# A change to a kernel

A Trainium2 kernel in raw Bass. Each change is traced through the code before it is run; then its result is given, and at the end why.

## The inputs

From the reference program:

~~~python
D_MODEL = 1024
BATCH = 1
SEQ = 256
DEPTH = 2
N_MIXERS = 2
N_META = 16
GDN_HEADS = 8
GDN_HEAD_DIM = 128
GDN_WIDTH = GDN_HEADS * GDN_HEAD_DIM
GDN_CONV = 4
CHUNK = 64
META_PAD = (-N_META) % CHUNK
SC_WIDTH = D_MODEL
SC_CONV = 3
D_FF = 2816
FFN_CONV = 3
N_LAYERS_A = (DEPTH + 1) // 2
N_LAYERS_B = DEPTH // 2
ALPHA = (2.0 * DEPTH) ** 0.25
BETA_INIT = (8.0 * DEPTH) ** -0.25
LN_EPS = 1e-5
RMS_EPS = 1e-6
L2_EPS = 1e-6
DEPTH_2 = 1
FOURIER_GROUPS = 4
FOURIER_WIDTH = D_MODEL // 2
FOURIER_GROUP_DIM = FOURIER_WIDTH // FOURIER_GROUPS
MLA_HEADS = 8
QK_NOPE_DIM = 64
QK_ROPE_DIM = 32
V_HEAD_DIM = (D_MODEL // 2) // MLA_HEADS
Q_LORA_RANK = 384
KV_LORA_RANK = 256
Q_BLOCK = 128
ROPE_THETA = 10000.0
NORM_EPS = 1e-6
N_ADA = 9
W_IN_COLS = FOURIER_WIDTH + Q_LORA_RANK + KV_LORA_RANK + QK_ROPE_DIM + 2 * D_MODEL
SPLIT_1 = FOURIER_WIDTH
SPLIT_2 = SPLIT_1 + Q_LORA_RANK
SPLIT_3 = SPLIT_2 + KV_LORA_RANK
SPLIT_4 = SPLIT_3 + QK_ROPE_DIM
_drawn_inputs = setup_inputs
def setup_inputs(seed=0):
    out = dict(first_inputs(seed))
    for name, value in second_inputs(seed + 1).items():
        if name != "x":
            out[name + "_2"] = value
    return out
def setup_inputs(seed=0):
    import zlib
    import numpy as np
    out = dict(_drawn_inputs(seed))
    spreads = {}
    factors = {'a_norm': 8.0,
     'ada_b_2': 4.644,
     'ffn1_norm_2': 8.0,
     'mix_norm_2': 8.0,
     'q_norm_2': 8.0,
     'w_q_up_2': 8.0,
     'kv_norm_2': 8.0,
     'w_kv_up_2': 4.573,
     'w_mla_out_2': 4.599,
     'ffn2_norm_2': 64.0,
     'final_norm_2': 8.847}
    for name, (base, spread) in spreads.items():
        noise = np.random.default_rng([zlib.crc32(name.encode()), seed]).standard_normal(out[name].shape)
        drawn = base * np.exp(spread * noise) if base else spread * noise
        out[name] = __import__('jax').numpy.asarray(drawn.astype(out[name].dtype))
    for name, factor in factors.items():
        out[name] = (out[name] * factor).astype(out[name].dtype)
    return out
~~~

## The kernel

This version passes the check below. Parts that the changes do not touch are left out, as marked.

~~~python
from contextlib import ExitStack
import numpy as np
import concourse.bass as bass
from concourse import mybir
F32 = mybir.dt.float32
F32R = mybir.dt.float32r
I32 = mybir.dt.int32
ALU = mybir.AluOpType
ACT = mybir.ActivationFunctionType
AX = mybir.AxisListType
P = 128
D = 1024
KT = D // P
SEQ = 256
META = 16
TOK = SEQ + META
D_FF = 2816
FT = D_FF // P
HEADS = 8
# ... lines 20 to 23 left out
LN_EPS, RMS_EPS, L2_EPS, NORM_EPS = 1e-5, 1e-6, 1e-6, 1e-6
SM_SCALE = 96 ** -0.5
# ... lines 26 to 32 left out
SLOTS = 4
# ... lines 34 to 38 left out
        self.name, self.first, self.units, self.blocks = name, first, units, blocks
def plan():
    first, out = 0, []
    for name, units, blocks in [
        ("a_in", 32, KT), ("a_out", 8, KT), ("up0", 2 * FT, KT), ("down0", 16, SLOT_BLOCKS),
        ("b_cx", 16, KT), ("b_gate", 8, KT), ("b_out", 8, KT), ("up1", 2 * FT, KT), ("down1", 16, SLOT_BLOCKS),
        ("up2", 2 * FT, KT), ("down2", 16, SLOT_BLOCKS), ("mix", 48, KT),
        ("up3", 2 * FT, KT), ("down3", 16, SLOT_BLOCKS),
    ]:
        out.append(Phase(name, first, units, blocks))
        first += units
    return out
PHASES = plan()
PH = {p.name: p for p in PHASES}
UNITS = PHASES[-1].first + PHASES[-1].units
BLOCKS_AFTER = {p.name: q.blocks for p, q in zip(PHASES, PHASES[1:])}
ADA_OPS = 9 * KT
# ... lines 56 to 61 stand in the diff
RHS_AT = {"x": 0, "gdn": 8, "ln0": 16, "ln1": 24, "ln2": 32, "rms0": 40, "rms1": 48, "rms2": 56}
C_IDENT, C_MEAN, C_ONES, C_CAUSAL, C_CAUSAL_META, C_SAME_META, C_LEVEL = range(7)
C_PAIR = C_LEVEL
N_CONST = C_LEVEL + LEVELS
_at = 0
def _place(n):
# ... lines 68 to 70 left out
V_ACONV = _place(24 * 4)
# ... lines 72 to 86 left out
def build(nc, io):
    ctx = ExitStack()
    with ctx:
        sem = lambda name: ctx.enter_context(nc.semaphore(name))
        base = (nc.sbuf_base + 63) // 32 * 32
        spot = [base]
        def at(name, shape, dt, offset):
            return nc.alloc_sbuf_tensor_at(name, shape, dt, offset=offset)
# ... lines 95 to 101 left out
        hf = new("hf", [P, KT, TOK])
        xb_at = spot[0]
        xb = new("xb", [P, KT, TOK])
        hhi = new("hhi", [P, KT, TOK], F32R)
        hlo_at = spot[0]
        hlo = new("hlo", [P, KT, TOK], F32R)
        sqb = at("sqb", [P, KT, TOK], F32, hlo_at)
        arena = spot[0]
        ahi = new("ahi", [P, FT, N_F0], F32R)
        alo = new("alo", [P, FT, N_F0], F32R)
        acc = new("acc", [P, 9, D])
        ring_at = spot[0]
        ring = new("ring", [P, 2, D])
        tb = new("tb", [P, 2, TOK])
        ab = new("ab", [P, 2, TOK])
        sb = new("sb", [P, 2, TOK])
        cm = new("cm", [P, N_CONST, P])
        vec = new("vec", [P, N_VEC])
        small = new("small", [P, 512])
# ... lines 121 to 123 left out
        spot[0] = arena
# ... lines 125 to 141 left out
        spot[0] = arena
# ... lines 143 to 149 left out
        qt = new("qt", [P, HEADS, SEQ])
        kt_ = new("kt", [P, HEADS, SEQ])
        vt = new("vt", [P, 2, 512])
        pf = new("pf", [P, 2, 4, SEQ])
        rot = at("rot", [P, HEADS, SEQ], F32, ring_at)
# ... lines 155 to 161 stand in the diff
        pr = at("pr", [P, 2, 2, SEQ], F32, ring_at)
        pt = at("pt", [P, 2, 2, SEQ], F32, ring_at + 4 * SEQ * 4)
        outb = at("outb", [P, KT, SEQ], F32, arena)
        cs = at("cs", [P, 2, SEQ], F32, small_end)
        pos = at("pos", [P, SEQ], I32, small_end)
        ps = [ctx.enter_context(nc.psum_tensor(f"ps{i}", [P, 512], F32)) for i in range(8)]
        raw_loaded = [sem(f"raw_loaded{s}") for s in range(SLOTS)]
        hi_split = sem("hi_split")
        lo_split = sem("lo_split")
        unit_done = sem("unit_done")
        tiles_read = sem("tiles_read")
        ld_x, ld_small, ld_cm, ld_ada = sem("ld_x"), sem("ld_small"), sem("ld_cm"), [sem("ld_ada0"), sem("ld_ada1")]
        ada_done = sem("ada_done")
        rhs_hi, rhs_ready = sem("rhs_hi"), sem("rhs_ready")
        a_tap, a_conv, a_act = sem("a_tap"), sem("a_conv"), sem("a_act")
        f_tap, f_conv, f_gate, hid_hi, hid_ready = sem("f_tap"), sem("f_conv"), sem("f_gate"), sem("hid_hi"), sem("hid_ready")
        mean_mm, xc_ready, sq_ready, var_mm, y_ready, hf_ready = (sem(n) for n in ("mean_mm", "xc_ready", "sq_ready", "var_mm", "y_ready", "hf_ready"))
        sum_ready, guess_ready, eps_ready = sem("sum_ready"), sem("guess_ready"), sem("eps_ready")
        dve_step, act_step = sem("dve_step"), sem("act_step")
        out_done = sem("out_done")
        sums = sb[:, 1, :]
# ... lines 183 to 186 left out
        mm_ab, ab_ready, mm_gate, g_dve, g_act, gl_ready, mm_cum = (sem(n) for n in ("mm_ab", "ab_ready", "mm_gate", "g_dve", "g_act", "gl_ready", "mm_cum"))
        sq_gdn, mm_norm, cols_ready, d_diff, d_exp, m_ready = (sem(n) for n in ("sq_gdn", "mm_norm", "cols_ready", "d_diff", "d_exp", "m_ready"))
        mm_gb, mm_cb, mm_tr, tr_read, mm_x, x_ready, mm_y, tu_ready, gu0_ready, mm_t0 = (sem(n) for n in ("mm_gb", "mm_cb", "mm_tr", "tr_read", "mm_x", "x_ready", "mm_y", "tu_ready", "gu0_ready", "mm_t0"))
        mm_v0, v0_read, vm_ready, mm_s0, mm_o0, s_ready = (sem(n) for n in ("mm_v0", "v0_read", "vm_ready", "mm_s0", "mm_o0", "s_ready"))
        mm_ks, r_ready, mm_vn, vn_ready, mm_ds, mm_o, o_read, og_ready = (sem(n) for n in ("mm_ks", "r_ready", "mm_vn", "vn_ready", "mm_ds", "mm_o", "o_read", "og_ready"))
# ... lines 192 to 198 stand in the diff
        def wide(x):
            return x[:].rearrange("p a n -> p (a n)")[:, 0:2 * SEQ]
        def col(i):
            return vec[:, bass.ds(i, 1)]
        def eps_of(eps):
            c = 316 + (eps == RMS_EPS)
            return small[:, c:c + 1]
        def ln_shift(i):
# ... lines 207 to 212 stand in the diff
            return lambda m: small[:, 3 * KT * i + m:3 * KT * i + m + 1]
        def blocks_at(kind, b0, n):
            at_ = kind * MB * P + b0 * P
            return kvq[:, at_:at_ + n * P] if b0 < MB else kvqm[:, kind * P:(kind + 1) * P]
        def S_(i):
            return small[:, i * NBLK:(i + 1) * NBLK]
        def split_hi(act, t, s, blocks):
            if not blocks:
                return
            act.wait_ge(raw_loaded[s], t * 16 + 16)
            if not isinstance(t, int) or t:
                act.wait_ge(unit_done, t * SLOTS + (s + 1 - SLOTS))
            nc.scalar.activation(whi[:, s, 0:blocks * P], raw[:, s, 0:blocks * P], ACT.Copy).then_inc(hi_split, 1)
        def split_lo(dve, t, s, blocks):
            if not blocks:
                return
            dve.wait_ge(hi_split, t * SLOTS + (s + 1))
            nc.vector.tensor_tensor(wlo[:, s, 0:blocks * P], raw[:, s, 0:blocks * P],
                                    whi[:, s, 0:blocks * P], ALU.subtract).then_inc(lo_split, 1)
        def steps(eng, phase, body):
            t0, n = phase.first // SLOTS, phase.units // SLOTS
            after = BLOCKS_AFTER.get(phase.name, 0)
            whole = n if after == phase.blocks else n - 1
            with eng.Fori(0, whole) as i:
                body(i + t0, i, phase.blocks)
            if whole < n:
                body(n - 1 + t0, n - 1, after)
# ... lines 240 to 252 left out
        def _(sp):
            sp.dma_start(vec[:], io["vec"]).then_inc(ld_small, 16)
            sp.dma_start(pos[64:96, :], io["pos"]).then_inc(ld_small, 16)
            sp.dma_start(wab[:], io["w_ab"]).then_inc(ld_small, 16)
            for k in range(KT):
                sp.dma_start(hf[:, k, :], io["x"][:, k, :]).then_inc(ld_x, 16)
            def load(p, t, i):
                for s in range(SLOTS):
                    if not isinstance(t, int) or t:
                        sp.wait_ge(lo_split, t * SLOTS + (s + 1 - SLOTS))
                    sp.dma_start(raw[:, s, 0:p.blocks * P], io["w_" + p.name][i * SLOTS + s]).then_inc(raw_loaded[s], 16)
            for p in PHASES:
                t0, n = p.first // SLOTS, p.units // SLOTS
                begin = 0
                if p.first == 0:
                    load(p, 0, 0)
                    sp.dma_start(cm[:], io["cm"]).then_inc(ld_cm, 16)
                    begin = 1
                with sp.Fori(begin, n) as i:
                    load(p, i + t0, i)
            for m in range(KT):
                sp.wait_ge(y_ready, 7 * KT + m + 1)
                sp.dma_start(io["out"][:, m, :], outb[:, m, :]).then_inc(out_done, 16)
            sp.wait_ge(out_done, 16 * KT)
        @block.gpsimd
        def _(pool):
            pool.wait_ge(tiles_read, 4 + PH["up0"].first)
            nc.gpsimd.memset(acc[:], 0.0).then_inc(ada_done, 1)
            for o in range(2):
                pool.dma_start(ring[:, o, :], io["ada_w"][o]).then_inc(ld_ada[o], 16)
            with pool.Fori(1, ADA_OPS // 2) as i:
# ... lines 284 to 286 left out
            pool.wait_ge(tiles_read, SLOTS + PH["mix"].first)
            pool.dma_start(dft[:], io["dft"]).then_inc(ld_dft, 16)
        @block.scalar
        def _(act):
            mine = Steps(act, act_step)
            def rhs_round(version, k, src, n):
                nc.scalar.activation(hhi[:, k, 0:n], src, ACT.Copy).then_inc(rhs_hi, 1)
            act.wait_ge(ang_ready, 1)
            nc.scalar.activation(cs[64:96, 1, :], tb[64:96, 1, 0:SEQ], ACT.Sin)
            nc.scalar.activation(cs[64:96, 0, :], ab[64:96, 1, 0:SEQ], ACT.Sin).then_inc(cs_ready, 1)
# ... lines 297 to 305 left out
            def a_kvq(i, before=True):
                for s in range(SLOTS):
# ... lines 308 to 311 left out
                    nc.scalar.activation(tb[:, s % 2, :], ps[s][:, 0:TOK], ACT.Copy,
                                         scale=col(u * 4 + (V_ACONV + 3))).then_inc(a_tap, 1)
# ... lines 314 to 351 left out
            for g, (b0, n) in enumerate(GROUPS):
                for kind, (dst, scales) in enumerate([(lambda b: ktm[:, b, :], 15), (lambda b: blocks_at(2, b, 1), 2)]):
                    act.wait_ge(mm_tr, 2 * g + kind + 1)
                    for j in range(n):
                        last = nc.scalar.activation(dst(b0 + j), ps[2 * (g % 2) + kind][:, j * P:(j + 1) * P], ACT.Copy,
                                                    scale=S_(scales)[:, b0 + j:b0 + j + 1])
# ... lines 358 to 392 left out
            def act_splits(phase):
                def body(t, i, blocks):
                    for s in range(SLOTS):
                        split_hi(act, t + 1, s, blocks)
                steps(act, phase, body)
            def act_hidden(name, n, taps=None):
                def body(t, i, blocks):
                    for p in range(2):
                        s0, s1 = 2 * p, 2 * p + 1
                        j = i * 2 + p
                        act.wait_ge(unit_done, t * SLOTS + (s0 + 1))
                        if taps is not None:
                            c = j + CONV_AT[name]
                            nc.scalar.activation(tb[:, p, 0:n], ps[s0][:, 0:n], ACT.Copy, scale=col(j * 3 + taps)).then_inc(f_tap, 1)
                            split_hi(act, t + 1, s0, blocks)
                            act.wait_ge(f_conv, c * 2 + 2)
                            nc.scalar.activation(sb[:, p, 0:n], tb[:, p, 0:n], ACT.Silu).then_inc(f_gate, 1)
                        else:
                            nc.scalar.activation(sb[:, p, 0:n], ps[s0][:, 0:n], ACT.Silu).then_inc(f_gate, 1)
                            split_hi(act, t + 1, s0, blocks)
                        split_hi(act, t + 1, s1, blocks)
                        act.wait_ge(tiles_read, t * SLOTS + (SLOTS + s0 + 2))
                        nc.scalar.activation(ahi[:, j, 0:n], ab[:, p, 0:n], ACT.Copy).then_inc(hid_hi, 1)
                steps(act, PH[name], body)
            def act_square(m, n, src):
                nc.scalar.activation(sqb[:, m, 0:n], src[:, m, 0:n], ACT.Square).then_inc(sq_ready, 1)
            def act_norm(i, n, eps, shift, version=None, src=None, ready=None):
                mine(nc.scalar.activation(small[:, 314:315], eps_of(eps), ACT.Ln))
                if src is not None:
                    for m in range(KT):
                        ready(m)
                        act_square(m, n, src)
                act.wait_ge(var_mm, i + 1)
                mine(nc.scalar.activation(tb[:, 0, 0:n], ps[5][:, 0:n], ACT.Ln, bias=eps_of(eps)))
                mine.after()
                nc.scalar.activation(ab[:, 0, 0:n], tb[:, 0, 0:n], ACT.Exp, scale=-0.5).then_inc(guess_ready, 1)
                if version:
                    for m in range(KT):
                        act.wait_ge(y_ready, i * KT + m + 1)
                        nc.scalar.activation(hhi[:, m, 0:n], xb[:, m, 0:n], ACT.Identity, bias=shift(m)).then_inc(rhs_hi, 1)
                if i < 4:
# ... lines 434 to 447 stand in the diff
                        for k in range(2):
                            split_hi(act, t + 1, s + k, blocks)
                        m = j * 2 + s // 2
                        act.wait_ge(tiles_read, t * SLOTS + (SLOTS + s + 2))
                        nc.scalar.activation(sqb[:, m, 0:SEQ], hf[:, m, 0:SEQ], ACT.Square).then_inc(sq_ready, 1)
                steps(act, PH[name], body)
            act.wait_ge(eps_ready, 1)
            nc.scalar.activation(small[:, 300:308], vec[:, V_C:V_C + KT], ACT.Silu).then_inc(c_ready, 1)
            act_splits(PH["a_out"])
# ... lines 457 to 460 left out
            def b_cx(t, i, blocks):
                for p in range(2):
                    act.wait_ge(unit_done, t * SLOTS + (2 * p + 1))
                    act.wait_ge(tiles_read, t * SLOTS + (2 * p + SLOTS))
                    nc.scalar.activation(tb[:, p, 0:N_F0], ps[2 * p][:, 0:N_F0], ACT.Copy).then_inc(f_tap, 1)
                    split_hi(act, t + 1, 2 * p, blocks)
                    split_hi(act, t + 1, 2 * p + 1, blocks)
            def b_gate(t, i, blocks):
                for s in range(SLOTS):
                    split_hi(act, t + 1, s, blocks)
                    act.wait_ge(tiles_read, t * SLOTS + (SLOTS + s + 1))
                    nc.scalar.activation(ahi[:, i * SLOTS + s, 0:N_B], ab[:, s % 2, 0:N_B], ACT.Copy).then_inc(hid_hi, 1)
            steps(act, PH["b_cx"], b_cx)
            steps(act, PH["b_gate"], b_gate)
            act_splits(PH["b_out"])
            act_ln(2, N_B, "ln2")
            act_hidden("up1", N_F1, V_FCONV + FT * 3)
            act_splits(PH["down1"])
            act_ln(3, N_F1)
            MIX = PH["mix"]
            M0 = MIX.first // SLOTS
            def mix_splits(u, k=1):
# ... lines 483 to 490 stand in the diff
                act.wait_ge(unit_done, MIX.first + u + 1)
                b_ = ps[u % SLOTS]
                if u == 0:
                    nc.scalar.activation(krot[64:96, :], b_[64:96, 0:SEQ], ACT.Copy).then_inc(tiles_read, 1)
                elif u < X_UF:
                    nc.scalar.activation(lat[:, u - X_LAT, :], b_[:, 0:SEQ], ACT.Copy).then_inc(tiles_read, 1)
                    act.wait_ge(tiles_read, SLOTS + MIX.first + u + 1)
                    nc.scalar.activation(lsq[:, u - X_LAT, :], lat[:, u - X_LAT, :], ACT.Square).then_inc(ls_sq, 1)
                else:
                    nc.scalar.activation(uf[:, u - X_UF, :], b_[:, 0:SEQ], ACT.Copy).then_inc(tiles_read, 1)
                mix_splits(u)
                if u == X_GA - 2:
                    act.wait_ge(lat_v, 1)
                    nc.scalar.activation(wide(ab), wide(tb), ACT.Abs_reciprocal_sqrt).then_inc(lat_guess, 1)
            for j in range(5):
                act.wait_ge(lat_y, j + 1)
                nc.scalar.activation(lhi[:, j, :], lat[:, j, :], ACT.Copy, scale=col(V_QN + j)).then_inc(lat_hi, 1)
# ... lines 508 to 541 left out
            for h in range(HEADS + 2):
                if h < HEADS:
# ... lines 544 to 546 left out
                    for c in range(2):
                        last = nc.scalar.activation(pr[:, h % 2, c, :], ps[4 + h % 2][:, c * SEQ:(c + 1) * SEQ], ACT.Exp,
                                                    scale=SM_SCALE, bias=small[:, 112 + 2 * h + c:113 + 2 * h + c],
# ... lines 550 to 555 left out
                if 0 <= h - 1 < HEADS:
                    g = h - 1
                    act.wait_ge(t_mm, g + 1)
                    if g >= 2:
                        act.wait_ge(o_mm, g - 1)
                    nc.scalar.activation(pt[:, g % 2, :, :], ps[6 + g % 2][:, :].rearrange("p (c n) -> p c n", n=SEQ), ACT.Copy).then_inc(t_read, 1)
                if h >= 2:
                    g = h - 2
                    half = slice((g % 2) * 64, (g % 2) * 64 + 64)
                    act.wait_ge(o_mm, g + 1)
                    nc.scalar.activation(ohi[half, g // 2, :], ps[6 + g % 2][half, 0:SEQ], ACT.Copy).then_inc(o_hi, 1)
            nc.scalar.activation(gates[:, 12:16, :], gates[:, 12:16, :], ACT.Sigmoid).then_inc(gates_ready, 1)
            for u in range(X_MO, X_OUT):
                mix_splits(u)
                act.wait_ge(tiles_read, SLOTS + MIX.first + u + 1)
                m = 2 * (u - X_MO)
                nc.scalar.activation(hhi[:, m:m + 2, 0:SEQ], xb[:, m:m + 2, 0:SEQ], ACT.Copy).then_inc(y_hi, 1)
            for u in range(X_OUT, MIX.units):
# ... lines 574 to 581 stand in the diff
        def _(dve):
            mine = Steps(dve, dve_step)
            def step(instruction):
                mine(instruction)
                mine.after()
            def rsqrt(out, x, n, tmp):
                step(nc.vector.tensor_scalar(out.bitcast(I32), x.bitcast(I32), -0.5, 1597463007.0, ALU.mult, ALU.add))
# ... lines 589 to 592 left out
            def rhs_rest(version, k, src, n):
                dve.wait_ge(rhs_hi, RHS_AT[version] + k + 1)
                nc.vector.tensor_tensor(hlo[:, k, 0:n], src, hhi[:, k, 0:n], ALU.subtract).then_inc(rhs_ready, 1)
            nc.vector.memset(small[:, 0:1], 0.0).then_inc(tiles_read, SLOTS)
# ... lines 597 to 628 left out
            def conv(u, i, s):
                t_ = tb[:, s % 2, :]
# ... lines 631 to 789 left out
            def dve_residual(name, n, off):
                phase = PH[name]
# ... lines 792 to 795 left out
                def body(t, i, blocks, last=False):
                    for s in range(0, SLOTS, per):
                        m = i * (SLOTS // per) + s // per
                        dve.wait_ge(unit_done, t * SLOTS + (s + per))
                        nc.vector.scalar_tensor_tensor(xb[:, m, 0:n], hf[:, m, off:off + n], ALPHA, ps[s][:, 0:n],
                                                       ALU.mult, ALU.add).then_inc(tiles_read, per)
                        dve.wait_ge(tiles_read, t * SLOTS + (SLOTS + s + per))
                        nc.vector.tensor_tensor(sums[:, 0:n], sums[:, 0:n], xb[:, m, 0:n], ALU.add).then_inc(sum_ready, 1)
                        if not last or s < SLOTS - per:
                            rest(t, i, s, blocks)
                            if name in ADA_AT:
                                for j in range(2):
                                    dve_ada(i * 4 + (ADA_AT[name] + s + j), j)
# ... lines 809 to 814 left out
            def dve_hidden(name, n, taps=None):
                def body(t, i, blocks):
                    for p in range(2):
                        s0, s1 = 2 * p, 2 * p + 1
                        j = i * 2 + p
                        if taps is not None:
                            c = j + CONV_AT[name]
                            dve.wait_ge(f_tap, c + 1)
                            nc.vector.scalar_tensor_tensor(tb[:, p, 0:n], ps[s0][:, 1:n + 1], col(j * 3 + (taps + 1)),
                                                           tb[:, p, 0:n], ALU.mult, ALU.add).then_inc(f_conv, 1)
                            dve.wait_ge(f_conv, c * 2 + 1)
                            nc.vector.scalar_tensor_tensor(tb[:, p, 0:n], ps[s0][:, 2:n + 2], col(j * 3 + (taps + 2)),
                                                           tb[:, p, 0:n], ALU.mult, ALU.add).then_inc(f_conv, 1)
                        split_lo(dve, t + 1, s0, blocks)
                        dve.wait_ge(f_gate, j + (GATE_AT[name] + 1))
                        dve.wait_ge(unit_done, t * SLOTS + (s1 + 1))
                        off = 0 if taps is None else 2
                        nc.vector.tensor_tensor(ab[:, p, 0:n], sb[:, p, 0:n], ps[s1][:, off:off + n], ALU.mult).then_inc(tiles_read, 2)
                        if name in ADA_AT:
                            dve_ada(i * 2 + (ADA_AT[name] + p), p)
                        dve.wait_ge(hid_hi, j + (HID_AT[name] + 1))
                        nc.vector.tensor_tensor(alo[:, j, 0:n], ab[:, p, 0:n], ahi[:, j, 0:n], ALU.subtract).then_inc(hid_ready, 1)
                        split_lo(dve, t + 1, s1, blocks)
                steps(dve, PH[name], body)
            def dve_norm(i, n, src, eps, gain, shift, version=None, dst=None, meanwhile=None):
                if i < 4:
                    dve.wait_ge(mean_mm, i + 1)
                    for m in range(KT):
                        nc.vector.tensor_tensor(xb[:, m, 0:n], xb[:, m, 0:n], ps[4][:, 0:n], ALU.subtract).then_inc(xc_ready, 1)
                if meanwhile:
                    meanwhile()
                dve.wait_ge(guess_ready, i + 1)
                v_, y_, t_ = tb[:, 0, 0:n], ab[:, 0, 0:n], sb[:, 0, 0:n]
                step(nc.vector.tensor_tensor(t_, y_, y_, ALU.mult))
                step(nc.vector.scalar_tensor_tensor(v_, ps[5][:, 0:n], eps, t_, ALU.add, ALU.mult))
                step(nc.vector.scalar_tensor_tensor(y_, v_, 3.0, y_, ALU.subtract, ALU.mult))
                dst = xb if dst is None else dst
                for m in range(KT):
                    nc.vector.scalar_tensor_tensor(dst[:, m, 0:n], src[:, m, 0:n], gain(m), y_, ALU.mult, ALU.mult).then_inc(y_ready, 1)
                if version:
                    for m in range(KT):
                        dve.wait_ge(rhs_hi, RHS_AT[version] + m + 1)
                        nc.vector.scalar_tensor_tensor(hlo[:, m, 0:n], xb[:, m, 0:n], shift(m), hhi[:, m, 0:n],
                                                       ALU.add, ALU.subtract).then_inc(rhs_ready, 1)
# ... lines 859 to 892 left out
            def b_gate(t, i, blocks):
                for s in range(SLOTS):
# ... lines 895 to 901 left out
                    nc.vector.tensor_tensor(alo[:, m, 0:N_B], ab[:, s % 2, 0:N_B], ahi[:, m, 0:N_B], ALU.subtract).then_inc(hid_ready, 1)
            steps(dve, PH["b_cx"], b_cx)
            dve.wait_ge(tiles_read, SLOTS + PH["b_gate"].first)
# ... lines 905 to 912 left out
            def mix_splits(u, k=1):
                for v in range(u, u + k):
                    nxt = v + SLOTS
                    split_lo(dve, M0 + nxt // SLOTS, nxt % SLOTS, KT)
            step(nc.vector.memset(sums[:, 0:SEQ], 0.0))
            dve.wait_ge(mods_mm, 3)
            step(nc.vector.tensor_tensor(small[:, 0:72], ps[6][:, 0:72], vec[:, V_ADAB:V_ADAB + 72], ALU.add))
# ... lines 920 to 926 stand in the diff
                    mine(last)
            last.then_inc(mods_ready, 1)
            dve.wait_ge(mods_ready, 1)
            def gated_residual(t, i, blocks, per, gate, squares=None):
                for s in range(0, SLOTS, per):
                    m = i * (SLOTS // per) + s // per
                    dve.wait_ge(unit_done, t * SLOTS + (s + per))
                    nc.vector.scalar_tensor_tensor(hf[:, m, 0:SEQ], ps[s][:, 0:SEQ], small[:, bass.ds(m + gate * KT, 1)],
                                                   hf[:, m, 0:SEQ], ALU.mult, ALU.add).then_inc(tiles_read, per)
                    for j in range(per):
                        split_lo(dve, t + 1, s + j, blocks)
                    if squares is not None:
                        add_squares(squares, m)
# ... lines 940 to 953 stand in the diff
            dve.wait_ge(lat_mm, 1)
            for f0, f1, at_ in ((0, 3, 0), (3, 5, SEQ)):
                last = nc.vector.tensor_scalar(wide(tb)[:, at_:at_ + SEQ], ps[4][:, at_:at_ + SEQ], 1.0 / ((f1 - f0) * P), NORM_EPS, ALU.mult, ALU.add)
            last.then_inc(lat_v, 1)
            mix_splits(X_UF + 2)
            dve.wait_ge(lat_guess, 1)
            step(nc.vector.tensor_tensor(wide(sb), wide(ab), wide(ab), ALU.mult))
            step(nc.vector.tensor_tensor(wide(tb), wide(tb), wide(sb), ALU.mult))
            step(nc.vector.scalar_tensor_tensor(wide(ab), wide(tb), 3.0, wide(ab), ALU.subtract, ALU.mult))
            for j in range(5):
                at_ = 0 if j < 3 else SEQ
                nc.vector.tensor_tensor(lat[:, j, :], lat[:, j, :], wide(ab)[:, at_:at_ + SEQ], ALU.mult).then_inc(lat_y, 1)
            mix_splits(X_UF + 3)
            for j in range(5):
                dve.wait_ge(lat_hi, j + 1)
                nc.vector.scalar_tensor_tensor(llo[:, j, :], lat[:, j, :], col(V_QN + j), lhi[:, j, :], ALU.mult, ALU.subtract).then_inc(lat_ready, 1)
# ... lines 970 to 1003 left out
            for h in range(HEADS + 2):
# ... lines 1005 to 1025 left out
                if h >= 2:
                    g = h - 2
                    half = slice((g % 2) * 64, (g % 2) * 64 + 64)
                    dve.wait_ge(o_hi, g + 1)
                    nc.vector.tensor_tensor(olo[half, g // 2, :], ps[6 + g % 2][half, 0:SEQ], ohi[half, g // 2, :], ALU.subtract).then_inc(o_ready, 1)
            dve.wait_ge(gates_ready, 1)
            for u in range(X_MO, X_OUT + 1):
                if u < X_OUT:
                    dve.wait_ge(unit_done, MIX.first + u + 1)
                    m = 2 * (u - X_MO)
                    t_ = gates[:, 8 + m:10 + m, :]
                    step(nc.vector.tensor_tensor(t_, t_, ps[u % SLOTS][:, :].rearrange("p (g n) -> p g n", n=SEQ), ALU.mult))
                    nc.vector.tensor_tensor(xb[:, m:m + 2, 0:SEQ], xb[:, m:m + 2, 0:SEQ], t_, ALU.add).then_inc(tiles_read, 1)
                    mix_splits(u)
                if u > X_MO:
                    m = 2 * (u - 1 - X_MO)
                    dve.wait_ge(y_hi, u - X_MO)
                    nc.vector.tensor_tensor(hlo[:, m:m + 2, 0:SEQ], xb[:, m:m + 2, 0:SEQ], hhi[:, m:m + 2, 0:SEQ], ALU.subtract).then_inc(y_lo, 1)
# ... lines 1044 to 1051 stand in the diff
        def _(pe):
            def unit(t, s, blocks, n, rhi, rlo, out=None, first=True, last=True, k0=0, k_wait=None):
                pe.wait_ge(lo_split, t * SLOTS + (s + 1))
                if first:
                    pe.wait_ge(tiles_read, t * SLOTS + (s + 1))
                out = ps[s][:, 0:n] if out is None else out
                for k in range(blocks):
                    if k_wait is not None:
# ... lines 1060 to 1064 left out
                ins.then_inc(unit_done, 1)
            def first_step(t, n, version):
                for s in range(2):
                    pe.wait_ge(lo_split, t * SLOTS + s + 1)
                    pe.wait_ge(tiles_read, t * SLOTS + s + 1)
                    for k in range(KT):
                        if s == 0:
                            pe.wait_ge(rhs_hi, RHS_AT[version] + k + 1)
                        w = slice(k * P, (k + 1) * P)
                        nc.tensor.matmul(ps[s][:, 0:n], whi[:, s, w], hhi[:, k, 0:n], start=k == 0, stop=False)
                        nc.tensor.matmul(ps[s][:, 0:n], wlo[:, s, w], hhi[:, k, 0:n], start=False, stop=False)
                for s in range(2):
                    for k in range(KT):
                        if s == 0:
                            pe.wait_ge(rhs_ready, RHS_AT[version] + k + 1)
                        ins = nc.tensor.matmul(ps[s][:, 0:n], whi[:, s, k * P:(k + 1) * P], hlo[:, k, 0:n], start=False, stop=k == KT - 1)
# ... lines 1081 to 1090 stand in the diff
            def one(u):
                a_unit(u // SLOTS, u % SLOTS)
            def a_unit(t, s):
                unit(t, s, KT, TOK, lambda k: hhi[:, k, 0:TOK], lambda k: hlo[:, k, 0:TOK])
            pe.wait_ge(ld_small, 48)
            pe.wait_ge(ld_x, 16 * KT)
            for k in range(KT):
                last = nc.tensor.matmul(ps[7][0:2 * HEADS, 0:TOK], wab[:, k, :], hf[:, k, :], start=k == 0, stop=k == KT - 1)
# ... lines 1099 to 1258 left out
            def pe_norm(i, n):
                if i < 4:
                    pe.wait_ge(sum_ready, SUMS_AT[i] + KT)
                    nc.tensor.matmul(ps[4][:, 0:n], cm[:, C_MEAN, :], sums[:, 0:n], start=True, stop=True).then_inc(mean_mm, 1)
                if i >= 4:
                    pe.wait_ge(sum_ready, SUMS_AT[i] + KT)
                    nc.tensor.matmul(ps[5][:, 0:n], cm[:, C_MEAN, :], sums[:, 0:n], start=True, stop=True).then_inc(var_mm, 1)
                    return
                for m in range(KT):
                    pe.wait_ge(sq_ready, i * KT + m + 1)
                    last = nc.tensor.matmul(ps[5][:, 0:n], cm[:, C_MEAN, :], sqb[:, m, 0:n], start=m == 0, stop=m == KT - 1)
                last.then_inc(var_mm, 1)
# ... lines 1271 to 1279 left out
            with pe.Fori(t0, t0 + 2) as t:
                for s in range(SLOTS):
                    unit(t, s, KT, N_B, lambda k: ahi[:, k, 0:N_B], lambda k: alo[:, k, 0:N_B],
                         k_wait=None if s else lambda k: pe.wait_ge(hid_ready, HID_AT["b_gate"] + k + 1))
            pe_norm(2, N_B)
            mods(3, 4, 5)
            stream(PH["up1"], N_B, "ln2")
            down("down1", N_F1)
            pe_norm(3, N_F1)
# ... lines 1289 to 1296 stand in the diff
                def k_wait(k):
                    if version:
                        pe.wait_ge(rhs_ready, RHS_AT[version] + k + 1)
                    elif k % 2 == 0:
                        pe.wait_ge(y_lo, k // 2 + 1)
                unit(M0 + u // SLOTS, u % SLOTS, KT, SEQ, lambda k: hhi[:, k, 0:SEQ], lambda k: hlo[:, k, 0:SEQ],
# ... lines 1303 to 1385 left out
            for h in range(HEADS + 2):
# ... lines 1387 to 1399 left out
                if 0 <= h - 1 < HEADS:
                    g = h - 1
                    pe.wait_ge(p_ready, g + 1)
                    if g >= 2:
                        pe.wait_ge(o_ready, g - 1)
# ... lines 1405 to 1407 left out
                    last.then_inc(t_mm, 1)
                if h >= 2:
                    g = h - 2
                    pe.wait_ge(t_read, g + 1)
                    half = (g % 2) * 64
                    for kc in range(2):
                        last = nc.tensor.matmul(ps[6 + g % 2][half:half + 64, 0:SEQ], vt[:, kc, g * 64:(g + 1) * 64], pt[:, g % 2, kc, :], start=kc == 0, stop=kc == 1)
                    last.then_inc(o_mm, 1)
            pe.wait_ge(o_ready, HEADS)
            for u in range(X_MO, X_OUT):
# ... lines 1418 to 1425 stand in the diff
    i, j = np.arange(P)[:, None], np.arange(P)[None, :]
    same = i // META == j // META
    out = [i == j, np.full((P, P), 1.0 / D), np.ones((P, P)), i <= j, same & (i <= j), same]
    out.append(-1.0 * ((i >> 1 == j >> 1) & (i < j)))
    for l in range(1, LEVELS):
# ... lines 1431 to 1471 left out
    for at_, v_ in ((V_ALOG, a["a_log"][0]), (V_DT, a["a_dt_bias"][0])):
# ... lines 1473 to 1532 left out
~~~

## The check

Each version is built for the chip and then run in the instruction-level simulator with its race detector on. The run must end, and the outputs must be finite and agree with the reference within bounds. A version can fail by a data race, a semaphore race, a deadlock, NaN or inf, wrong values, a read of memory that it has not written, or a refusal by the build. The simulator fills memory that was never written with NaN and refuses most reads of bytes that still belong to an earlier tile.

## Change 1, to the kernel above

~~~diff
--- before.py
+++ after.py
@@ -56,6 +56,8 @@
 ADA_AT = {"up0": 0, "down0": FT, "b_cx": FT + 16, "b_gate": FT + 24, "up1": FT + 28}
 CONV_AT = {"up0": 0, "b_cx": FT, "up1": FT + KT}
 GATE_AT = {"up0": 0, "up1": FT, "up2": 2 * FT, "up3": 3 * FT}
+LATE_AT = {"up2": 0, "up3": FT}
+N_SH = SEQ + 2
 HID_AT = {"up0": 0, "b_gate": FT, "up1": FT + KT, "up2": 2 * FT + KT, "up3": 3 * FT + KT}
 SUMS_AT = {i: i * KT for i in range(8)}
 X_LAT, X_UF, X_GA, X_Q, X_K, X_V, X_GB, X_GC, X_FO, X_MO, X_OUT = 1, 6, 10, 14, 17, 19, 20, 28, 32, 36, 40
@@ -155,7 +157,8 @@
         lsq = at("lsq", [P, 5, SEQ], F32, spot[0])
         fhi = new("fhi", [P, 4, SEQ], F32R)
         flo = new("flo", [P, 4, SEQ], F32R)
-        assert spot[0] <= ring_at, (spot[0], ring_at)
+        assert spot[0] <= ring_at - SEQ * 4, (spot[0], ring_at)
+        rt = at("rt", [P, SEQ], F32, ring_at - SEQ * 4)
         spot[0] = arena + SEQ * 4
         ohi = new("ohi", [P, 4, SEQ], F32R)
         olo = new("olo", [P, 4, SEQ], F32R)
@@ -192,7 +195,7 @@
         mods_mm, mods_ready, ls_sq, lat_mm, lat_y, lat_hi, lat_ready = (sem(n) for n in ("mods_mm", "mods_ready", "ls_sq", "lat_mm", "lat_y", "lat_hi", "lat_ready"))
         four1, pf_ready, four2, f_hi, f_ready = (sem(n) for n in ("four1", "pf_ready", "four2", "f_hi", "f_ready"))
         q_mm, q_read, k_mm, k_read, v_mm, v_read = (sem(n) for n in ("q_mm", "q_read", "k_mm", "k_read", "v_mm", "v_read"))
-        rope_ready, s_mm, m_ready2, p_exp, p_ready, t_mm, t_read, o_mm, o_hi, o_ready, gates_ready, lat_v, lat_guess = (sem(n) for n in ("rope_ready", "s_mm", "m_ready2", "p_exp", "p_ready", "t_mm", "t_read", "o_mm", "o_hi", "o_ready", "gates_ready", "lat_v", "lat_guess"))
+        rope_ready, s_mm, m_ready2, p_exp, p_ready, t_mm, t_read, o_mm, o_hi, o_ready, gates_ready, lat_v, lat_guess, late_g, late_u = (sem(n) for n in ("rope_ready", "s_mm", "m_ready2", "p_exp", "p_ready", "t_mm", "t_read", "o_mm", "o_hi", "o_ready", "gates_ready", "lat_v", "lat_guess", "late_g", "late_u"))
         ld_dft, ang_ready, cs_ready, y_hi, y_lo = (sem(n) for n in ("ld_dft", "ang_ready", "cs_ready", "y_hi", "y_lo"))
         c_ready, b_tap = sem("c_ready"), sem("b_tap")
         ogb = at("ogb", [P, HEADS, N_A], F32, arena)
@@ -207,6 +210,8 @@
             return lambda m: col(V_LN + (2 * i + 1) * KT + m)
         def ln_gain(i):
             return lambda m: col(V_LN + 2 * i * KT + m)
+        def shifts(i):
+            return small[:, 3 * KT * i:3 * KT * i + KT].unsqueeze(2).to_broadcast([P, KT, 2])
         def a_of(i):
             return lambda m: small[:, 72 + KT * i + m:73 + KT * i + m]
         def sh_of(i):
@@ -434,14 +439,31 @@
                     for m in range(KT):
                         act.wait_ge(y_ready, i * KT + m + 1)
                         nc.scalar.activation(hf[:, m, 0:n], xb[:, m, 0:n], ACT.Identity, bias=shift(m)).then_inc(hf_ready, 1)
-                        if i == 3 and m:
-                            act.wait_ge(hf_ready, i * KT + m)
-                            act_square(m - 1, n, hf)
-                if i == 3:
-                    act.wait_ge(hf_ready, 4 * KT)
-                    act_square(KT - 1, n, hf)
             def act_ln(i, n, version=None):
                 act_norm(i, n, LN_EPS, ln_shift(i), version, xb, lambda m: act.wait_ge(xc_ready, i * KT + m + 1))
+            def act_late_norm(i, which, version, ready, squares=None):
+                mine(nc.scalar.activation(small[:, 314:315], eps_of(RMS_EPS), ACT.Abs_reciprocal_sqrt))
+                ready()
+                nc.scalar.activation(hhi[:, :, SEQ:N_SH], shifts(which), ACT.Copy)
+                for m in range(KT):
+                    nc.scalar.activation(hhi[:, m, 0:SEQ], hf[:, m, 0:SEQ], ACT.Copy, scale=a_of(which)(m)).then_inc(rhs_hi, 1)
+                if squares is not None:
+                    for m in range(KT):
+                        nc.scalar.activation(squares[:, m, 0:SEQ], hf[:, m, 0:SEQ], ACT.Square).then_inc(sq_ready, 1)
+                act.wait_ge(var_mm, i + 1)
+                nc.scalar.activation(ab[:, 0, 0:SEQ], ps[5][:, 0:SEQ], ACT.Abs_reciprocal_sqrt, bias=eps_of(RMS_EPS)).then_inc(guess_ready, 1)
+            def act_hidden_late(name):
+                def body(t, i, blocks):
+                    for p in range(2):
+                        s0, s1 = 2 * p, 2 * p + 1
+                        j = i * 2 + p
+                        split_hi(act, t + 1, s0, blocks)
+                        act.wait_ge(late_g, j + (LATE_AT[name] + 1))
+                        nc.scalar.activation(sb[:, p, 0:SEQ], tb[:, p, 0:SEQ], ACT.Silu, bias=small[:, 302 + p:303 + p]).then_inc(f_gate, 1)
+                        split_hi(act, t + 1, s1, blocks)
+                        act.wait_ge(tiles_read, t * SLOTS + (SLOTS + s0 + 2))
+                        nc.scalar.activation(ahi[:, j, 0:SEQ], ab[:, p, 0:SEQ], ACT.Copy).then_inc(hid_hi, 1)
+                steps(act, PH[name], body)
             def act_down_squares(name, i):
                 def body(t, j, blocks):
                     for s in range(0, SLOTS, 2):
@@ -483,8 +505,11 @@
                 for v in range(u, u + k):
                     nxt = v + SLOTS
                     split_hi(act, M0 + nxt // SLOTS, nxt % SLOTS, KT)
-            act_norm(4, SEQ, RMS_EPS, sh_of(0), "rms0")
-            act_hidden("up2", SEQ)
+            def mods_there():
+                act.wait_ge(mods_ready, 1)
+                act.wait_ge(hf_ready, 4 * KT)
+            act_late_norm(4, 0, "rms0", mods_there, squares=xb)
+            act_hidden_late("up2")
             act_down_squares("down2", 5)
             act_norm(5, SEQ, RMS_EPS, sh_of(1), "rms1")
             for u in range(X_GA):
@@ -574,8 +599,8 @@
                 mix_splits(u)
                 act.wait_ge(tiles_read, SLOTS + MIX.first + u + 1)
                 nc.scalar.activation(qt[:, u - X_OUT, :], hf[:, u - X_OUT, 0:SEQ], ACT.Square).then_inc(sq_ready, 1)
-            act_norm(6, SEQ, RMS_EPS, sh_of(2), "rms2")
-            act_hidden("up3", SEQ)
+            act_late_norm(6, 2, "rms2", lambda: act.wait_ge(tiles_read, SLOTS + PH["up3"].first))
+            act_hidden_late("up3")
             act_down_squares("down3", 7)
             act_norm(7, SEQ, RMS_EPS, None)
         @block.vector
@@ -920,7 +945,7 @@
             for i in range(3):
                 step(nc.vector.scalar_tensor_tensor(small[:, 72 + KT * i:80 + KT * i], small[:, (3 * i + 1) * KT:(3 * i + 2) * KT], 1.0,
                                                     vec[:, V_NORM + KT * i:V_NORM + KT * (i + 1)], ALU.add, ALU.mult))
-            step(nc.vector.tensor_scalar(small[:, 72:72 + 3 * KT], small[:, 72:72 + 3 * KT], -0.5, None, ALU.mult))
+            mine(nc.vector.tensor_scalar(small[:, 72 + KT:72 + 2 * KT], small[:, 72 + KT:72 + 2 * KT], -0.5, None, ALU.mult))
             for g in (2, 8):
                 last = nc.vector.tensor_scalar(small[:, g * KT:(g + 1) * KT], small[:, g * KT:(g + 1) * KT], 0.5, None, ALU.mult)
                 if g == 2:
@@ -940,14 +965,47 @@
             def add_squares(norm, m):
                 dve.wait_ge(sq_ready, m + (norm * KT + 1))
                 dve.wait_ge(sum_ready, m + (SUMS_AT[norm]))
-                nc.vector.tensor_tensor(sums[:, 0:SEQ], sums[:, 0:SEQ], (qt if norm == 6 else sqb)[:, m, 0:SEQ], ALU.add).then_inc(sum_ready, 1)
+                nc.vector.tensor_tensor(sums[:, 0:SEQ], sums[:, 0:SEQ], {4: xb, 6: qt}.get(norm, sqb)[:, m, 0:SEQ], ALU.add).then_inc(sum_ready, 1)
             def down_squares(name, gate, norm):
                 step(nc.vector.memset(sums[:, 0:SEQ], 0.0))
                 steps(dve, PH[name], lambda t, i, blocks: gated_residual(t, i, blocks, 2, gate, norm))
-            for m in range(KT):
-                add_squares(4, m)
-            dve_norm(4, SEQ, hf, NORM_EPS, a_of(0), sh_of(0), "rms0")
-            dve_hidden("up2", SEQ)
+            def dve_late_norm(i, which, version, squares):
+                for m in range(KT):
+                    dve.wait_ge(rhs_hi, RHS_AT[version] + m + 1)
+                    if m == 0:
+                        nc.vector.tensor_tensor(hlo[:, :, SEQ:N_SH], shifts(which), hhi[:, :, SEQ:N_SH], ALU.subtract)
+                    nc.vector.scalar_tensor_tensor(hlo[:, m, 0:SEQ], hf[:, m, 0:SEQ], a_of(which)(m), hhi[:, m, 0:SEQ],
+                                                   ALU.mult, ALU.subtract).then_inc(rhs_ready, 1)
+                if squares:
+                    for m in range(KT):
+                        add_squares(i, m)
+                dve.wait_ge(guess_ready, i + 1)
+                v_, y_, t_ = tb[:, 0, 0:SEQ], ab[:, 0, 0:SEQ], sb[:, 0, 0:SEQ]
+                step(nc.vector.tensor_tensor(t_, y_, y_, ALU.mult))
+                step(nc.vector.scalar_tensor_tensor(v_, ps[5][:, 0:SEQ], NORM_EPS, t_, ALU.add, ALU.mult))
+                step(nc.vector.scalar_tensor_tensor(rt[:], v_, 3.0, y_, ALU.subtract, ALU.mult))
+            def dve_hidden_late(name):
+                def body(t, i, blocks):
+                    for p in range(2):
+                        s0, s1 = 2 * p, 2 * p + 1
+                        j = i * 2 + p
+                        dve.wait_ge(unit_done, t * SLOTS + (s0 + 1))
+                        nc.vector.tensor_copy(small[:, 302 + p:303 + p], ps[s0][:, SEQ:SEQ + 1])
+                        nc.vector.scalar_tensor_tensor(tb[:, p, 0:SEQ], ps[s0][:, 0:SEQ], -0.5, rt[:], ALU.mult, ALU.mult).then_inc(late_g, 1)
+                        split_lo(dve, t + 1, s0, blocks)
+                        dve.wait_ge(unit_done, t * SLOTS + (s1 + 1))
+                        nc.vector.tensor_copy(small[:, 304 + p:305 + p], ps[s1][:, SEQ:SEQ + 1])
+                        nc.vector.scalar_tensor_tensor(ab[:, p, 0:SEQ], ps[s1][:, 0:SEQ], -0.5, rt[:], ALU.mult, ALU.mult).then_inc(late_u, 1)
+                        dve.wait_ge(f_gate, j + (GATE_AT[name] + 1))
+                        dve.wait_ge(late_u, j + (LATE_AT[name] + 1))
+                        nc.vector.scalar_tensor_tensor(ab[:, p, 0:SEQ], ab[:, p, 0:SEQ], small[:, 304 + p:305 + p], sb[:, p, 0:SEQ],
+                                                       ALU.add, ALU.mult).then_inc(tiles_read, 2)
+                        split_lo(dve, t + 1, s1, blocks)
+                        dve.wait_ge(hid_hi, j + (HID_AT[name] + 1))
+                        nc.vector.tensor_tensor(alo[:, j, 0:SEQ], ab[:, p, 0:SEQ], ahi[:, j, 0:SEQ], ALU.subtract).then_inc(hid_ready, 1)
+                steps(dve, PH[name], body)
+            dve_late_norm(4, 0, "rms0", squares=True)
+            dve_hidden_late("up2")
             down_squares("down2", 2, 5)
             dve_norm(5, SEQ, hf, NORM_EPS, a_of(1), sh_of(1), "rms1")
             mix_splits(0, X_UF + 2)
@@ -1044,8 +1102,8 @@
             step(nc.vector.memset(sums[:, 0:SEQ], 0.0))
             for i in range(2):
                 gated_residual(M0 + X_OUT // SLOTS + i, i, KT, 1, 5, squares=6)
-            dve_norm(6, SEQ, hf, NORM_EPS, a_of(2), sh_of(2), "rms2")
-            dve_hidden("up3", SEQ)
+            dve_late_norm(6, 2, "rms2", squares=False)
+            dve_hidden_late("up3")
             down_squares("down3", 8, 7)
             dve_norm(7, SEQ, hf, NORM_EPS, lambda m: col(V_NORM + 3 * KT + m), None, dst=outb)
         @block.tensor
@@ -1081,10 +1139,12 @@
                     ins.then_inc(unit_done, 1)
                 for s in range(2, SLOTS):
                     unit(t, s, KT, n, lambda k: hhi[:, k, 0:n], lambda k: hlo[:, k, 0:n])
-            def stream(phase, n, version=None):
+            def stream(phase, n, version=None, norm=None):
                 t0 = phase.first // SLOTS
                 if version:
                     first_step(t0, n, version)
+                if norm:
+                    pe_norm(norm, SEQ)
                 with pe.Fori(t0 + (1 if version else 0), t0 + phase.units // SLOTS) as t:
                     for s in range(SLOTS):
                         unit(t, s, KT, n, lambda k: hhi[:, k, 0:n], lambda k: hlo[:, k, 0:n])
@@ -1289,8 +1349,7 @@
             mods(6, 7, 8)
             MIX = PH["mix"]
             M0 = MIX.first // SLOTS
-            pe_norm(4, SEQ)
-            stream(PH["up2"], SEQ, "rms0")
+            stream(PH["up2"], N_SH, "rms0", norm=4)
             down("down2", SEQ)
             pe_norm(5, SEQ)
             def mix_tile(u, version):
@@ -1418,8 +1477,7 @@
                 mix_blocks(u, out_place(u, ohi, olo), lambda: pe.wait_ge(tiles_read, MIX.first + u + 1))
             for u in range(X_OUT, MIX.units):
                 mix_tile(u, None)
-            pe_norm(6, SEQ)
-            stream(PH["up3"], SEQ, "rms2")
+            stream(PH["up3"], N_SH, "rms2", norm=6)
             down("down3", SEQ)
             pe_norm(7, SEQ)
 def constants():
~~~

### Trace

1. The hunks in order.
 - Constants: adds `LATE_AT` and `N_SH` = 258.
 - SBUF: `rt`, 1024 bytes a partition, at `ring_at - SEQ * 4`, with the assert tightened by the same amount.
 - Semaphores: `late_g`, `late_u`.
 - `shifts(i)`: a broadcast view of `small`, [P, 8, 2].
 - Scalar engine: norm 3 loses its squares of `hf` into `sqb`. `act_late_norm` writes `hhi`, optional squares, and `ab[:, 0]`. `act_hidden_late` uses `small[:, 302:304]`, `sb`, `tb`, `ahi`.
 - Scalar call sites: norms 4 and 6, phases up2 and up3.
 - Vector engine: only `small[:, 80:88]` is now scaled by -0.5. `add_squares` takes `xb` for norm 4. `dve_late_norm` writes `hlo` and `rt`; `dve_hidden_late` writes `small[:, 302:306]`, `tb`, `ab`, `alo`.
 - Vector call sites: norms 4 and 6, up2 and up3.
 - Tensor engine: `stream` runs `pe_norm` after `first_step`, and width rises from 256 to 258 on banks 0 to 3.

2. `rt` lies in the last 1024 bytes of `acc`, since `ring` follows `acc` directly. Could it overwrite modulation sums still to be read? The Vector engine executes `dve.wait_ge(mods_mm, 3)` before any of the late norm, and `mods(6, 7, 8)` is the last such call on the Tensor engine. The tightened assert also keeps `fhi` and `flo` below it. No overlap appears in the printed lines.

3. Widths and operands. `hhi` and `hlo` rows hold `TOK` = 272 elements, so columns 256 and 257 exist. Output is 258 fp32 = 1032 bytes, under the 2 KiB bank. `shifts(0)` covers `small[:, 0:8]` and `shifts(2)` covers `small[:, 48:56]`, agreeing with `sh_of`. Every new Vector instruction has at most one PSUM tensor input: `ps[s0]` with `rt`, `ps[s1]` with `rt`, and `ps[5]` with `t_`. These operands are legal.

4. Do the shift columns have a writer ordered before use? The Scalar engine writes `hhi[:, :, SEQ:N_SH]`, then the eight scaled copies, each with `.then_inc(rhs_hi, 1)`. The Trainium skill's PSUM page calls the ScalarE and VectorE queues strict FIFO, and an engine-attached increment fires on completion. The Vector engine waits for `rhs_hi` at 41 before reading the columns. It writes the low columns before its first `rhs_ready` increment. The Tensor engine waits for 41 on both. The earlier write has no increment of its own, but sits ahead of the first signalled one on the same queue.

5. Norm 4, can the three engines proceed? `mods_ready` reaches 1, and `hf_ready` reaches 32 from norms 0 to 3. `rhs_hi` goes 41 to 48 and `rhs_ready` 41 to 48. `first_step` then completes units 0 and 1, followed by 2 and 3. Meanwhile the Scalar engine makes eight squares in `xb`, taking `sq_ready` from 32 to 40, and `add_squares(4, m)` waits for `m + 33`. `sum_ready` rises from 32 to 40, and `pe_norm(4)` waits for `SUMS_AT[4] + KT` = 40. `var_mm` becomes 5 and `guess_ready` becomes 5. No cycle forms here. Squares go to `xb` because `sqb` occupies `hlo`, which is being filled; they cannot clobber it.

6. up2, first trip: j = 0, p = 0. `unit_done` admits the Vector engine, which copies `small[:, 302:303]` and makes `tb`, with `late_g` = 1. The Scalar engine waits for `late_g` 1 and gives `f_gate` 45, matching `GATE_AT["up2"] + 1` = 45. `late_u` is awaited at 1 before the bias at column 304 is read. `tiles_read` rises by 2, and the Scalar wait of `t * 4 + 6` is met.
 Middle trip, j = 2: columns 302 and 304 are rewritten only after the Vector engine has passed `f_gate` and `hid_hi` of j = 0.
 Last, j = 21: `late_g` = 22 and `f_gate` = 66. up3 starts at `LATE_AT` = 22. These counts agree.
 Columns 300 to 307 held the activated conditioning vector. The 72 ada operations end with up1 (50 + 22), and those bytes are free.

7. Each norm counter must still be fed by the replaced norms. The old `dve_norm` ends its scaling with `.then_inc(y_ready, 1)` for eight values of m. `dve_late_norm` has `rhs_ready`, `sum_ready` through `add_squares`, and the `dve_step` increments, but no `y_ready`. Who waits on `y_ready` afterwards?
 - `act_norm(5, ..., "rms1")` stays and contains `act.wait_ge(y_ready, i * KT + m + 1)`: 41 for m = 0.
 - The output loop contains `sp.wait_ge(y_ready, 7 * KT + m + 1)`: 57 to 64.

8. Count by hand. Norms 0, 1, 2 and 3 give 32. Norm 4 now gives 0. `dve_norm(5, ...)` issues its eight scalings without waiting for the Scalar engine between them, giving 33 up to 40. The Scalar engine's first wait asks for 41.
 Could left-out code supply the missing eight? Before the change, eight per norm gave exactly 64 after norm 7, the last value the output loop asks for. An extra source would have let those waits pass before `outb` was written, contrary to a passing version. The diff adds no other increment.

9. What happens next? The Vector engine, with `y_ready` at 40, enters `if version:` and waits for `rhs_hi` at `RHS_AT["rms1"] + 1` = 49. `rhs_hi` is 48 after norm 4, and the 49th increment is the Scalar activation behind the wait for 41. The next `y_ready` increment belongs to `dve_norm(7)`, behind this Vector wait. The Scalar engine waits for the Vector engine and the Vector engine for the Scalar engine. The Tensor engine cannot get its `rms1` operand for the first mix tile, and the output DMAs stay at their wait for 57. Nothing depends on timing.

10. Remaining places. down2 reaches norm 5: `sq_ready` 41 to 48, `sum_ready` 48, `var_mm` 6 and `guess_ready` 6 all follow, so the stop lies after them. The arithmetic of the late norm also holds: `rt` carries `(v - 3) * y`, and the factor -0.5 is applied in the hidden body, which is why `a_of(0)` and `a_of(2)` lose it. Norm 6 has the same omission and would leave norm 7 sixteen short, but is never reached.

11. Ranking: the missing `y_ready` increments of norm 4 stop the kernel at norm 5 on every schedule. No earlier race, bad operand or unwritten read was found in the printed lines. The forecast is a deadlock between the Scalar and Vector engines, with `y_ready` at 40 against a wait for 41.

Verdict before the run: it deadlocks (chance of passing: 2 in 100).

### Result

The version deadlocked.

~~~text
DeadlockException: Deadlock detected!
simulate(): machine quiescent with 58 timeline(s) still parked — deadlock:
  core 0 I-10943: parked on SemWait { wait: SyncWait { sync_type: semaphore, id: 96, ant_name: Some("barrier_Pool_Activation_PE_DVE_SP_gather"), wait_mode: sem_ge_imm, wait_value: Some(4), wait_reg: None }, receive_overhead_ns: 8 }
  core 0 I-11001: parked on SemWait { wait: SyncWait { sync_type: semaphore, id: 105, ant_name: Some("lo_split"), wait_mode: sem_ge_reg, wait_value: None, wait_reg: Some("SP_tmp_669") }, receive_overhead_ns: 0 }
  core 0 I-2271: parked on SemWait { wait: SyncWait { sync_type: semaphore, id: 128, ant_name: Some("y_ready"), wait_mode: sem_ge_imm, wait_value: Some(41), wait_reg: None }, receive_overhead_ns: 8 }
  core 0 I-5157: parked on SemWait { wait: SyncWait { sync_type: semaphore, id: 114, ant_name: Some("rhs_hi"), wait_mode: sem_ge_imm, wait_value: Some(49), wait_reg: None }, receive_overhead_ns: 7 }
[cut]
~~~

## Trying a fix

Steps 7 to 9 found this fault. The Scalar timeline I-2271 is parked on `y_ready` at 41, while norms 0 to 3 and 5 supply 40; the Vector timeline I-5157 is parked on `rhs_hi` at 49. With the thresholds left as they are, norms 4 and 6 must each again supply eight.

~~~diff
--- before.py
+++ after.py
@@ -984,5 +984,6 @@
                 step(nc.vector.tensor_tensor(t_, y_, y_, ALU.mult))
                 step(nc.vector.scalar_tensor_tensor(v_, ps[5][:, 0:SEQ], NORM_EPS, t_, ALU.add, ALU.mult))
-                step(nc.vector.scalar_tensor_tensor(rt[:], v_, 3.0, y_, ALU.subtract, ALU.mult))
+                nc.vector.scalar_tensor_tensor(rt[:], v_, 3.0, y_, ALU.subtract, ALU.mult).then_inc(y_ready, KT)
+                dve.wait_ge(y_ready, (i + 1) * KT)
             def dve_hidden_late(name):
                 def body(t, i, blocks):
~~~

Writing `rt` now takes `y_ready` to 40 in norm 4 and 56 in norm 6, so norm 5 gives 41 to 48 and norm 7 gives 57 to 64, as the waits ask. The new Vector wait replaces the one in `step`, so `rt` is complete before the hidden loop reads it. The main risk is a fault after norm 5 that the deadlock hid, such as a use of `rt`'s bytes or a numeric error; the printed lines show none. Chance of passing: 86 in 100.

The patched version passed the check.

The run confirms that the kernel now ends with values within bounds; the patched version was not run on a chip. The patch cures the fault: one line feeds both norm 4 and norm 6, so norm 6 needs no separate mend. It adds no order beyond what `step` gave, since the `y_ready` wait takes the place of the `dve_step` one, and no part of the change is given up. The hidden fault that the forecast feared did not show.

## Why change 1 failed

A wait for at least a count names its own event only if every increment that its threshold assumes is still made. Here the rule follows from the code's arithmetic: `i * KT + m + 1` takes eight increments from each earlier norm. Before the change `dve_norm` served all eight norms and made them. A chip would hang too (not run): the Trainium skill's page on debugging hangs lists unsatisfiable semaphore waits as a cause.

The trace in hindsight. The forecast of the trace was right, and steps 7 and 8 decided it.

Step 9 has one false clause: "the output DMAs stay at their wait for 57". SP runs its weight loads first and is parked on `lo_split` at I-11001, so it has not reached the output loop.

Step 10's second omission, norm 6, is real. The failing version's code holds 48 increments of `y_ready` in all, of which 40 are made before the stop, against the 64 that the output loop asks for; the patched version supplies eight in norm 4 and eight in norm 6.

Step 8 inferred that left-out code adds no `y_ready`; the parked wait for 41 agrees. Steps 2 and 6 rest partly on left-out uses of `acc` and `small`; the patched version, which keeps `rt` and those columns, supports them in the simulator only.

To carry over. When a call that feeds a cumulative semaphore is removed, or replaced by one that feeds it a different count, recount that semaphore for every later wait on it, here `i * KT + m + 1` and `7 * KT + m + 1`. Then restore the increments or change the thresholds to match.
